# A change to a kernel

A Trainium2 kernel in Tile. Each change is traced through the code before it is run; then its result is given, and at the end why.

## The inputs

From the reference program:

~~~python
D_MODEL = 1024
BATCH = 1
SEQ = 512
DEPTH = 1
HEAD_DIM = 64
N_FOX_HEADS = 8
N_SB_HEADS = 8
FOX_WIDTH = N_FOX_HEADS * HEAD_DIM
SB_WIDTH = N_SB_HEADS * HEAD_DIM
IN_COLS = 3 * FOX_WIDTH + N_FOX_HEADS + 3 * SB_WIDTH + 2 * D_MODEL
D_FF = 2816
CONV_WIDTH = 3
Q_BLOCK = 128
LN_EPS = 1e-5
N_MOD = 6
DEEPNORM_ALPHA = (2.0 * DEPTH) ** 0.25
DEEPNORM_BETA = (8.0 * DEPTH) ** -0.25
ATTN_SCALE = HEAD_DIM ** -0.5
kernel_name = "fox_stickbreak_gated_hybrid_deepnorm_adaln"
_drawn_inputs = setup_inputs
def setup_inputs(seed: int = 0) -> dict:
    key = jax.random.key(seed)
    ks = jax.random.split(key, 17)
    f32 = jnp.float32
    d = D_MODEL
    nrm = lambda k, shape, s: jax.random.normal(k, shape, f32) * s
    return {
        "x": nrm(ks[0], (BATCH, SEQ, d), 1.0),
        "c": nrm(ks[1], (BATCH, d), 1.0),
        "w_ada": nrm(ks[2], (d, N_MOD * d), 0.1 * d ** -0.5),
        "b_ada": nrm(ks[3], (N_MOD * d,), 0.01),
        "w_in": nrm(ks[4], (d, IN_COLS), d ** -0.5),
        "b_forget": jnp.linspace(1.0, 5.0, N_FOX_HEADS, dtype=f32) + nrm(ks[5], (N_FOX_HEADS,), 0.1),
        "w_fox_proj": nrm(ks[6], (FOX_WIDTH, d), FOX_WIDTH ** -0.5),
        "w_sb_proj": nrm(ks[7], (SB_WIDTH, d), SB_WIDTH ** -0.5),
        "w_o": nrm(ks[8], (d, d), DEEPNORM_BETA * d ** -0.5),
        "ln1_g": 1.0 + nrm(ks[9], (d,), 0.02),
        "ln1_b": nrm(ks[10], (d,), 0.02),
        "w_up": nrm(ks[11], (d, 2 * D_FF), d ** -0.5),
        "conv_w": nrm(ks[12], (CONV_WIDTH, 2 * D_FF), CONV_WIDTH ** -0.5),
        "conv_b": nrm(ks[13], (2 * D_FF,), 0.01),
        "w_down": nrm(ks[14], (D_FF, d), DEEPNORM_BETA * D_FF ** -0.5),
        "ln2_g": 1.0 + nrm(ks[15], (d,), 0.02),
        "ln2_b": nrm(ks[16], (d,), 0.02),
    }
def setup_inputs(seed=0):
    import zlib
    import numpy as np
    out = dict(_drawn_inputs(seed))
    spreads = {}
    factors = {'b_ada': 6.635,
     'ln1_g': 2.728,
     'ln1_b': 2.798,
     'conv_b': 8.0,
     'ln2_g': 2.859,
     'ln2_b': 2.858}
    for name, (base, spread) in spreads.items():
        noise = np.random.default_rng([zlib.crc32(name.encode()), seed]).standard_normal(out[name].shape)
        drawn = base * np.exp(spread * noise) if base else spread * noise
        out[name] = __import__('jax').numpy.asarray(drawn.astype(out[name].dtype))
    for name, factor in factors.items():
        out[name] = (out[name] * factor).astype(out[name].dtype)
    return out
~~~

## The kernel

This version passes the check below. Parts that the changes do not touch are left out, as marked.

~~~python
from contextlib import ExitStack
import concourse.bass as bass
import concourse.tile as tile
from concourse import mybir
from concourse.masks import make_identity
from concourse._compat import with_exitstack
F32 = mybir.dt.float32
F32R = mybir.dt.float32r
BF16 = mybir.dt.bfloat16
AF = mybir.ActivationFunctionType
ALU = mybir.AluOpType
AX = mybir.AxisListType
PSUM = bass.MemoryType.PSUM
P = 128
T = 512
D = 1024
KT = D // P
NB = T // P
DFF = 2816
FT = DFF // P
FP = FT // 2
H = T // 2
NH = 8
ALPHA = 2.0 ** 0.25
EPS = 1e-5
NEG = -1.0e30
W1C = 904
NG = 5
PAIRS = [(1, p) for p in range(4)] + [(0, p) for p in range(4)]
TILES = [(c, p) for p in range(1, 8) for c in "qk"]
TILES += [("sb", j) for j in range(NG, KT)] + [("fox", j) for j in range(KT)]
NZ = 58
LOADS = 5
WBUFS = 3
AHEAD = 2
NSPLIT = 3
LATE = 8
ROWS = (3, 4)
EARLY = 2
GS = 7
SS = 10
GTILES = (3, 5, 7, 8, 12, 16, 20, 24)
WARM = 5, 3, 1
CUT = 5
FILL = (15, 18, 18), (11, 11, 11)
@with_exitstack
def layer_kernel(ctx: ExitStack, tc: tile.TileContext, out, xT, x, c8, wa0, wa1, bcol, w1, wct, wv, bf,
                 wp, wo, lncol, lnrow, wup, cwb, wdp):
    nc = tc.nc
    ctx.enter_context(tc.manual_schedule(engines={nc.sync.engine}))
    V, S, G, PE = nc.vector, nc.scalar, nc.gpsimd, nc.tensor
    cons = ctx.enter_context(tc.tile_pool(name="cons", bufs=1))
    t13 = [tc.dram_tile([P, 1024], F32, name=f"t13_{p}") for p in range(FP)]
    wgt = [tc.dram_tile([P, 512], F32, name=f"wgt_{q}") for q in range(FP)]
    t24 = tc.dram_tile([P, 1024], F32, name="t24")
    grow = [tc.dram_tile([1, D], F32, name=f"grow{i}") for i in range(2)]
    st1 = ExitStack()
    stg = ctx.enter_context(tc.tile_pool(name="stg", bufs=1))
    pp = ctx.enter_context(tc.tile_pool(name="pp", bufs=8, space=PSUM))
    zp = ctx.enter_context(tc.tile_pool(name="zp", bufs=1))
    pre = st1.enter_context(tc.tile_pool(name="pre", bufs=1))
    st0 = ExitStack()
    early = st0.enter_context(tc.tile_pool(name="early", bufs=1))
    cnt, state = [0], {"load": 0, "proc": 0}
    def nm(s):
        cnt[0] += 1
        return f"{s}_{cnt[0]}"
    def bank():
        return pp.tile([P, 512], F32, name=nm("ps"), tag="ps")
    def paced(start, after):
        d = mybir.DependencyInfo(mybir.DependencyClass.Sync, mybir.DependencyReason.DATA)
        tc.add_manual_dep(start.ins, after.ins.name, d, reason="paced")
    def const(shape, dt, s):
        return cons.tile(shape, dt, name=s, tag=s)
    def fl(ap):
        return ap.bitcast(F32)
    def hi_of(o, i, scale=1.0):
        S.activation(o, i, AF.Copy, scale=scale)
    def lo_of(o, i, hi):
        state["read"] = V.tensor_tensor(o, i, fl(hi), ALU.subtract)
        return state["read"]
    def preset(shape, dt, s):
        return pre.tile(shape, dt, name=s, tag=s)
    cbc = preset([P, D], F32, "cbc")
    crow = early.tile([P, P], F32, name="crow", tag="crow")
    c8s = early.tile([KT, P], F32, name="c8s", tag="c8s")
# ... lines 87 to 89 left out
    warm = early.tile([P, 512], BF16, name="warm", tag="warm")
# ... lines 91 to 93 left out
    sel = early.tile([P, KT], BF16, name="sel", tag="sel")
# ... lines 95 to 100 left out
    s3 = early.tile([P, KT], F32, name="s3", tag="s3")
    V.tensor_tensor(s3, ident[:, 0:KT], ident[:, 32:40], ALU.add)
    s = V.tensor_tensor(sel, s3, ident[:, 64:72], ALU.add)
    def top_half(ap):
        return ap.bitcast(BF16).rearrange("p (c t) -> p c t", t=2)[:, :, 1]
# ... lines 106 to 117 left out
    G.affine_select(tri, tri, pattern=[[-1, P]], compare_op=ALU.is_ge, fill=NEG, base=0, channel_multiplier=1)
# ... lines 119 to 128 left out
    def z(dt, s, shape=(P, 512)):
        return zp.tile(list(shape), dt, name=nm(s), tag="z", bufs=NZ)
    def mm3(ps, wh, wl, ah, al, first, last):
        PE.matmul(ps, wh, ah, start=first, stop=False)
        PE.matmul(ps, wh, al, start=False, stop=False)
        return PE.matmul(ps, wl, ah, start=False, stop=last)
    reads, held, pins, convs = [], [], {}, []
    items, depth = [], [LOADS - 1]
    def add_item(src, proc, cols=1024):
        items.append([src, proc, cols, None, None])
        return len(items) - 1
    def weights(i, ahead=AHEAD):
        while state["load"] < min(len(items), i + depth[0]):
            it = items[state["load"]]
            if it[2] == 512:
                late = state.get("late")
                it[3] = late.tile([P, 512], F32, name=nm("rl"), tag="rl", bufs=4) if late else z(F32, "rs")
            else:
                it[3] = stg.tile([P, 1024], F32, name=nm("raw"), tag="raw", bufs=LOADS)
            c = 0
            for src in it[0] if isinstance(it[0], list) else [it[0]]:
                w = src.shape[-1]
                d = nc.sync.dma_start(it[3][:, c : c + w], src)
                c += w
                if depth[0] < LOADS and state["load"] >= depth[0]:
                    if reads[state["load"] - depth[0]] is None:
                        release()
                    paced(d, reads[state["load"] - depth[0]])
            if len(it) > 5:
                G.dma_start(it[3], it[5], accum_op=ALU.add)
            state["load"] += 1
            while state["proc"] <= state["load"] - depth[0]:
                process()
        while state["proc"] < min(len(items), i + 1 + ahead):
            process()
        return items[i][4]
    def release():
        while held:
            k = held.pop(0)
            with tc.issue_after(state["read"].ins):
                items[k][1](items[k][3])
            reads[k] = state["read"]
    def process():
        it = items[state["proc"]]
        if state["proc"] in pins:
            state["lopin"] = pins[state["proc"]]()
        if getattr(it[1], "late", False):
            held.append(state["proc"])
            state["proc"] += 1
            reads.append(None)
            return
        if state["proc"] < EARLY:
            with tc.issue_after(state["k" if state["proc"] else "after"].ins):
                it[4] = it[1](it[3])
        else:
            it[4] = it[1](it[3])
        state["proc"] += 1
        reads.append(state["read"])
        release()
    def split_proc(r, cols=1024):
        h = stg.tile([P, 1024], F32R, name=nm("wh"), tag="wh", bufs=WBUFS)
        l = stg.tile([P, 1024], F32R, name=nm("wl"), tag="wl", bufs=WBUFS)
        state["hi"] = S.activation(h[:, 0:cols], r[:, 0:cols], AF.Copy)
        lo_of(l[:, 0:cols], r[:, 0:cols], h[:, 0:cols])
        return h, l
# ... lines 194 to 196 left out
    fpad = early.tile([P, KT, P], F32R, name="fpad", tag="fpad")
    with tc.issue_after(g.ins):
        G.memset(fl(fpad), 0.0)
    def heat(n):
        return [PE.matmul(grp[5], warm[:, 0:P], warm, start=True, stop=True) for _ in range(n)]
# ... lines 202 to 205 left out
    with tc.issue_after(m.ins):
        heat(WARM[1])
    def mod_sum(w, col, wt, c, e, by=None):
        o = modr[:, w, col, e : e + 1]
        state["read"] = V.scalar_tensor_tensor(wt[:, c], wt[:, c], 1.0, cbc[:, c] if by is None else by, ALU.mult, ALU.mult, accum_out=o)
        return state["read"]
    def mod_col(w, col, wt):
        mod_sum(w, col, wt, slice(0, D), 0)
        b, o = bcols[:, w, col : col + 1], modc[:, w, col : col + 1]
        return V.tensor_tensor(o, modr[:, w, col, 0:1], b, ALU.add)
    x0 = early.tile([P, 512], F32, name="x0", tag="x0")
    def first_load(j):
        wa = [early.tile([P, D], F32, name=nm("wa"), tag="wa", bufs=5) for _ in range(2)]
        r = stg.tile([P, 1024], F32, name=nm("raw"), tag="raw", bufs=LOADS)
# ... lines 220 to 257 left out
    def first_split(j):
        r = pend[j][2]
        h = stg.tile([P, 1024], F32R, name=nm("wh"), tag="wh", bufs=WBUFS)
        l = stg.tile([P, 1024], F32R, name=nm("wl"), tag="wl", bufs=WBUFS)
        if j:
            hi_of(h[:, 0:W1C], r[:, 0:W1C])
        else:
            state["h"] = S.activation(h[:, 0:384], r[:, 0:384], AF.Copy)
        pend[j][2:] = [h, l, r]
    def first_pad(j):
        h, l, r = pend[j][2:]
        if j == 0:
            c = slice(384, W1C)
            lo_of(l[:, c], r[:, c], h[:, c])
        f = slice(W1C - NH, W1C)
        hi_of(fpad[:, j, 0:NH], r[:, f])
        state["after"] = lo_of(fpad[:, j, 64 : 64 + NH], r[:, f], h[:, f])
# ... lines 275 to 307 left out
    def first_ops(j, g):
        h, l = pend[j][2:4]
        a, b = uh[j], ul[j]
        if g == 7:
            return [(fpad[:, j, :], a), (fpad[:, j, :], b)]
        c = slice(g * P, (g + 1) * P)
        return [(h[:, c], a), (l[:, c], a), (h[:, c], b)]
    def first_mm(j, gs):
        ops = [(g, n, m) for g in gs for n, m in enumerate(first_ops(j, g))]
        if j < KT - 1:
            rank = (0, 2, 4, 1, 3, 5)
            ops.sort(key=(lambda o: rank[o[1]] + 3 * (o[0] > 2) if o[0] < 5 else o[1] + 3 * (o[0] == 7)) if j == 0 else lambda o: o[1] + 3 * (o[0] == 7))
        for g, n, (w, u) in ops:
            PE.matmul(grp[g], w, u, start=j == 0 and n == 0, stop=j == KT - 1 and n == (1 if g == 7 else 2))
# ... lines 322 to 344 left out
    att = st2.enter_context(tc.tile_pool(name="att", bufs=1, reuse_waits="tile"))
    OFS = ((0, 0), (2, 0), (0, 128), (1, 0))
    SEG = (((0, 128), (128, 512)), ((0, 512),), ((0, 256),))
    ptc = [[att.tile([P, 384], F32R, name=f"ptc{i}{e}", tag=f"ptc{i}{e}") for e in range(2)] for i in range(2)]
    s2t = [att.tile([P, 512], F32R, name=f"s2_{i}", tag=f"s2_{i}") for i in range(4)]
    m2t = [att.tile([P, 512], F32R, name=f"m2_{i}", tag=f"m2_{i}") for i in range(4)]
# ... lines 351 to 354 left out
    chi = att.tile([NH, 2, 512], F32R, name="chi", tag="chi")
    fq = [z(F32, "fq", (NH, 512)) for i in range(2)]
    def forget_evac():
        S.activation(fq[0], grp[7][64 : 64 + NH, :], AF.Copy)
        V.scalar_tensor_tensor(fq[1], grp[7][0:NH, :], bfs, fq[0], ALU.add, ALU.add)
    def forget(after):
        with tc.issue_after(after.ins):
            S.activation(fq[0], fq[1], AF.Abs)
# ... lines 363 to 373 left out
    def decay_rows(h):
        n = slot_free(idx(0, h))
        if h < 4:
            G.memset(fl(m2t[n][64:68, :]), 1.0)
        G.dma_start(s2t[n][66:68, :], chi[h : h + 1, :, :])
        G.dma_start(m2t[n][64:66, :], chi[h : h + 1, :, :])
# ... lines 380 to 382 left out
    def slot_free(n):
        assert n < 4 or n - 4 in scored
        return n % 4
    def idx(br, h):
        return h if br == 1 else NH + h
# ... lines 388 to 419 left out
    def v_evac(br, j, half, ps):
        vv = z(F32R, "vv")
        v3 = vv.rearrange("s (p q d) -> s p q d", q=4, d=64)
        p3 = ps[:, half * 256 : (half + 1) * 256].rearrange("s (p q d) -> s p q d", q=2, d=64)
        hi_of(v3[:, :, 0::3, :], p3)
        lo_of(v3[:, :, 1:3, :], p3, v3[:, :, 0::3, :])
        vt[(br, j, half)] = vv
    def v_part(br, h, j):
        o = ((h // 2) % 2) * 256 + (h % 2) * P
        return vt[(br, j, h // 4)][:, o : o + P]
    vbk, vfi = {}, []
    def v_proc(r):
        h, l = split_proc(r)
        items[vfi[0]].append(state["hi"])
        return h, l
    def vgroup(br, q, n):
        if q == 0:
            vbk[br] = [bank() for _ in range(NB)]
        ps = vbk[br]
# ... lines 439 to 442 left out
        for k, j in kj:
# ... lines 444 to 448 left out
            if k == KT - 1:
                for half in range(2):
                    v_evac(br, j, half, ps[j])
            yield 3
    def proj(n, after):
        ps = bank()
        h, l = weights(n)
        for k in range(KT):
            c = slice(k * P, (k + 1) * P)
            mm3(ps, h[:, c], l[:, c], uh[k], ul[k], k == 0, k == KT - 1)
            yield 3
        after(ps)
    def stage_a(br, h):
        d = hd[(br, h)]
        bk = [bank(), bank(), bank()]
        def scores(i):
            b, o = OFS[i]
            w = (i + 1) * P
            tb = slice(i * P, (i + 1) * P)
            PE.matmul(bk[b][:, o : o + w], d["s1"][:, tb], d["m1"][:, 0:w], start=True, stop=False)
            PE.matmul(bk[b][:, o : o + w], d["s2"][:, tb], d["m2"][:, 0:w], start=False, stop=True)
        for i in (0, 2, 1, 3):
            scores(i)
        pt = [z(F32, "pt"), z(F32, "pt"), z(F32, "pt")]
        if br == 0:
            sm = att.tile([P, 12], F32, name=nm("sm"), tag="sm", bufs=3)
            for i in (0, 2, 1, 3):
                b, o = OFS[i]
                c = slice(o, o + (i + 1) * P)
                n, m = pt[b][:, c], mska[:, (3 - i) * P : 512]
                V.tensor_tensor_reduce(n, bk[b][:, c], m, -1.0, -NEG, ALU.add, ALU.min, sm[:, i : i + 1])
                S.activation(n, n, AF.Exp, scale=-1.0, bias=sm[:, i : i + 1], accum_out=sm[:, 4 + i : 5 + i])
            V.reciprocal(sm[:, 8:12], sm[:, 4:8])
            for i in (0, 2, 1, 3):
                b, o = OFS[i]
                c = slice(o, o + (i + 1) * P)
                V.tensor_scalar_mul(pt[b][:, c], pt[b][:, c], sm[:, 8 + i : 9 + i])
        else:
            for b in (0, 2, 1):
                w = SEG[b][-1][1]
                om = z(F32, "om")
                S.activation(om[:, 0:w], bk[b][:, 0:w], AF.Sigmoid, scale=-1.0)
                d["last"] = S.activation(pt[b][:, 0:w], bk[b][:, 0:w], AF.Sigmoid)
                G.memset(pt[b][:, SEG[b][0][1] - 1 : w : 384], 0.0)
                for s, e in SEG[b]:
                    d0 = om[:, s + 1 : e][:, ::-1]
                    V.tensor_tensor_scan(d0, d0, dg[:, 513 - (e - s) : 512][:, ::-1], 0.0, ALU.mult, ALU.max)
                    G.tensor_tensor(pt[b][:, s : e - 1], pt[b][:, s : e - 1], om[:, s + 1 : e], ALU.mult)
        d["pt"] = pt
        scored.add(idx(br, h))
        if br == 0 and h + 4 < NH:
            decay_rows(h + 4)
        if br == 1 and h >= 4 and gated:
            decay_rows(h - 4)
    TRL = (((0, 0), (0, 1), (0, 2), (0, 3)), ((1, 1), (1, 2), (1, 3)), ((3, 3), (2, 2), (2, 3)))
# ... lines 504 to 522 left out
    AVL = ((0, 0, 0, 0, 512), (1, 1, 0, 128, 384), (2, 2, 128, 256, 256), (3, 2, 0, 384, 128))
# ... lines 524 to 526 left out
        ps = bank()
        for a, src in enumerate((d["ph"], d["pl"])):
# ... lines 529 to 541 left out
    gt = [None, None]
    def ada_proc(n):
        def f(r):
            with tc.issue_after(state["turn" if n >= 24 else "read"].ins):
                mod_sum((4, 2, 3, 5)[n // 8], n % 8, r, slice(0, D), 0)
        f.late = n < 24
        return f
    def ada_done(n):
        weights(n, 0)
        release()
        yield 0
    def gate_rows(n, eng):
        i, j0, j1 = ((0, 0, KT), (1, 4, KT), (1, 0, 4))[n]
        if gt[i] is None:
            gt[i] = cons.tile([P, D], F32, name=f"gt{i}", tag="gt")
# ... lines 557 to 560 left out
        for b in range(4):
            eng.dma_start(row[:, b, :], t[32 * b : 32 * b + j1 - j0, :])
        yield 0
        eng.dma_start(gt[i][:, c], grow[i][:, c].broadcast_to([P, (j1 - j0) * P]))
        yield 0
    sg, ma, wps = {}, {}, {}
    def gate_after(br, j):
        def f(ps):
            sg[(br, j)] = z(F32, "sg")
            S.activation(sg[(br, j)], ps, AF.Sigmoid)
        return f
    def bproj(br, j, n, after):
        ps = bank()
        h, l = weights(n)
        for q in range(4):
            c = slice(((j % 2) * 4 + q) * P, ((j % 2) * 4 + q + 1) * P)
            mm3(ps, h[:, c], l[:, c], yh[(br, q)], yl[(br, q)], q == 0, q == 3)
            yield 3
        m = sg.pop((br, j))
        V.tensor_tensor(m, ps, m, ALU.mult)
        after(m)
    woh, wol = [], []
    def wo_proc(r):
        V.tensor_tensor(r, r, gt[0], ALU.mult)
        h = [z(F32R, "woh") for _ in range(2)]
        l = [z(F32R, "wol") for _ in range(2)]
        for e in range(2):
            c = slice(e * 512, (e + 1) * 512)
            hi_of(h[e], r[:, c])
            lo_of(l[e], r[:, c], h[e])
        woh.append(h)
        wol.append(l)
    def wdc_proc(r):
        h = [z(F32R, "wdh") for _ in range(2)]
        l = [z(F32R, "wdl") for _ in range(2)]
        for e in range(2):
            c = slice(e * 512, (e + 1) * 512)
            state["last"] = S.activation(h[e], r[:, c], AF.Copy)
            lo_of(l[e], r[:, c], h[e])
        return h, l
    def split_cols(cols):
        def f(r):
            return split_proc(r, cols)
        return f
    stream, sums = [], []
    adas = [0]
    skip = [0]
    def add_ada(n=1):
        for _ in range(n):
            if skip[0]:
                skip[0] -= 1
            elif adas[0] < 24:
                add_item(wa1[adas[0]], ada_proc(adas[0]))
                adas[0] += 1
                if adas[0] == 8:
                    stream.append((ada_done, (len(items) - 1,)))
                    sums.append([len(stream) + 3, (0, G)])
    marks = {}
    seq = PAIRS
    def add_proj(n, after):
        stream.append((proj, (add_item(wct[TILES.index(n)], split_proc), after)))
        flush_sum(len(stream))
    def flush_sum(n):
        if sums and n >= sums[0][0]:
            stream.append((gate_rows, sums.pop(0)[1]))
    wpi = {}
    def add_bproj(br, j, after):
        if j % 2 == 0:
            wpi[br] = add_item(wp[br, j // 2], split_proc)
        stream.append((bproj, (br, j, wpi[br], after)))
    def add_pair(p):
        br, pr = seq[p]
        for c, ev in (("q", q_evac), ("k", k_evac)):
            if (c, p) in TILES:
                add_proj((c, p), lambda ps, ev=ev: ev(br, pr, ps))
                marks[(p, c)] = len(stream)
                add_ada(p > 1)
    def add_values(br, ada):
        for j in range(4):
            late = br == 0 and j == 2
            n = add_item(wv[br, j], v_proc if late else split_proc)
            if late:
                vfi.append(n)
            stream.append((vgroup, (br, j, n)))
            add_ada(ada)
    def add_gate(br, j):
        add_proj(("sb" if br == 1 else "fox", j), gate_after(br, j))
        add_ada()
    gb = list(range(NG, KT))
    add_pair(1)
    add_values(1, 1)
    marks["v1"] = len(stream)
    add_pair(2)
    add_gate(1, gb.pop(0))
    add_pair(3)
    add_gate(1, gb.pop(0))
    add_pair(4)
    marks["vf"] = len(stream) + 2
    add_values(0, 0)
    add_gate(1, gb.pop(0))
    add_pair(5)
    marks["y1"] = len(stream)
    bj = list(range(KT))
    for p, nb in (6, 3), (7, 5):
        add_pair(p)
        for _ in range(nb):
            j = bj.pop(0)
            add_bproj(1, j, lambda m, j=j: ma.__setitem__(j, m))
    mh, ml = [], []
    def merge(j):
        def f(m):
            V.tensor_tensor(m, m, ma[j], ALU.add)
            a, b = z(F32R, "mh"), z(F32R, "ml")
            hi_of(a, m)
            lo_of(b, m, a)
            mh.append(a)
            ml.append(b)
        return f
    wos = [0]
    def add_wo():
        if wos[0] < KT:
            add_item(wo[wos[0]], wo_proc)
            wos[0] += 1
    for j in range(3):
        add_gate(0, j)
    marks["y0"] = len(stream)
    flush_sum(1 << 30)
    for j in range(KT):
        add_bproj(0, j, merge(j))
        if j < 5:
            add_wo()
        if j + 3 < KT:
            add_gate(0, j + 3)
    skip[0] = 0
    add_ada(24 - adas[0])
    while wos[0] < KT:
        add_wo()
    last_wo = len(items) - 1
    cur = {"n": 0, "g": None}
    lim = [0]
    def fill(n):
        while n > 0:
            if cur["g"] is None:
                if cur["n"] >= lim[0]:
                    return
                f, a = stream[cur["n"]]
                cur["g"] = f(*a)
            try:
                n -= next(cur["g"])
            except StopIteration:
                cur["g"] = None
                cur["n"] += 1
    def fill_to(mark):
        while cur["n"] < mark:
            fill(3)
# ... lines 716 to 730 left out
    last = hd[heads[1]]['last']
# ... lines 732 to 756 left out
    depth[0] = LOADS
    st2.close()
    st1.close()
    lnp = ctx.enter_context(tc.tile_pool(name="lnp", bufs=1))
    st3 = ExitStack()
    u2p = st3.enter_context(tc.tile_pool(name="u2p", bufs=1, reuse_waits="tile"))
    u2h = u2p.tile([P, KT, 512], F32R, name="u2h", tag="u2h")
    u2l = u2p.tile([P, KT, 512], F32R, name="u2l", tag="u2l")
# ... lines 765 to 774 left out
    def ln_stats(st):
        mv = cons.tile([P, 8], F32, name=nm("mv"), tag="mv", bufs=2)
        V.bn_aggr(mv[:, 0:2], st)
        v, s, y, t = mv[:, 2:3], mv[:, 3:4], mv[:, 4:5], mv[:, 5:6]
        S.activation(s, mv[:, 1:2], AF.Sqrt, bias=epsc)
        V.tensor_scalar_add(v, mv[:, 1:2], EPS)
        V.reciprocal(y, s)
        V.scalar_tensor_tensor(t, y, y, v, ALU.mult, ALU.mult)
        V.scalar_tensor_tensor(y, t, -3.0, y, ALU.add, ALU.mult)
        return mv[:, 0:1], y
    def ln_row(n):
        t = [z(F32, "lnr") for _ in range(2)]
        for e in range(2):
            nc.sync.dma_start(t[e], lnrow[n : n + 1, e * 512 : (e + 1) * 512].broadcast_to([P, 512]))
        if n % 2 == 0:
            for e in range(2):
                S.activation(t[e], t[e], AF.Copy, scale=-0.5 * ALPHA)
        else:
            for e in range(2):
                S.activation(t[e], t[e], AF.Copy, scale=ALPHA)
        return t
    cw = const([P, 2 * FT, 4], F32, "cw")
    nc.sync.dma_start(cw, cwb)
    x1 = []
    lnr = []
    o_st = {}
    def o_mm(i, ks):
        tb = slice(i * P, (i + 1) * P)
        if i not in o_st:
            xn = [z(F32, "xn") for _ in range(2)]
            for e in range(2):
                nc.sync.dma_start(xn[e], x[tb, e * 512 : (e + 1) * 512])
            o_st[i] = xn, [bank(), bank()]
        ps2 = o_st[i][1]
        for e in range(2):
            for k in ks:
                PE.matmul(ps2[e], mh[k][:, tb], woh[k][e], start=k == 0, stop=False)
                PE.matmul(ps2[e], mh[k][:, tb], wol[k][e], start=False, stop=False)
                PE.matmul(ps2[e], ml[k][:, tb], woh[k][e], start=False, stop=k == KT - 1)
    def o_norm(i):
        xn, ps2 = o_st.pop(i)
        st = cons.tile([P, 2, 6], F32, name=nm("st"), tag="st", bufs=2)
        for e in range(2):
            ps = ps2[e]
            V.scalar_tensor_tensor(xn[e], xn[e], ALPHA, ps, ALU.mult, ALU.add)
            V.bn_stats(st[:, e, :], xn[e])
        mu, rs = ln_stats(st)
        for e in range(2):
            V.tensor_scalar(xn[e], xn[e], mu, rs, ALU.subtract, ALU.mult)
        x1.append(xn)
    def o_turn(i):
        tb = slice(i * P, (i + 1) * P)
        xn = x1[i]
        pts = [bank(), bank()]
        ufs = [z(F32, "uf2"), z(F32, "uf2")]
        for e in range(2):
            for q in range(4):
                PE.transpose(pts[e][:, q * P : (q + 1) * P], xn[e][:, q * P : (q + 1) * P], ident)
        for q in range(4):
            c = slice(q * P, (q + 1) * P)
            S.activation(ufs[0][:, c], pts[0][:, c], AF.Identity, bias=bm[:, q : q + 1], scale=gm[:, q : q + 1])
            V.tensor_scalar(ufs[1][:, c], pts[1][:, c], gm[:, q + 4 : q + 5], bm[:, q + 4 : q + 5], ALU.mult, ALU.add)
        for e in range(2):
            uf = ufs[e].rearrange("p (a b) -> p a b", b=P)
            hi_of(u2h[:, 4 * e : 4 * e + 4, tb], uf)
            state["turn"] = lo_of(u2l[:, 4 * e : 4 * e + 4, tb], uf, u2h[:, 4 * e : 4 * e + 4, tb])
    def o_x1(i, e):
        if not lnr:
            lnr.extend([ln_row(0), ln_row(1)])
        V.tensor_tensor(x1[i][e], x1[i][e], lnr[0][e], ALU.mult)
        V.tensor_tensor(x1[i][e], x1[i][e], lnr[1][e], ALU.add)
    def raw_proc(r):
        return r
    def halves_proc(r):
        h, l = z(F32R, "wdh"), z(F32R, "wdl")
        hi_of(h, r[:, 0:512])
        pin = state.pop("lopin", None)
        if pin:
            with tc.issue_after(pin.ins):
                lo_of(l, r[:, 0:512], h)
        else:
            lo_of(l, r[:, 0:512], h)
        return h, l
    def pair_proc(p):
        def f(r):
            b = items[pi[p][0]][4]
            if p > 1:
                g = z(F32, "wg")
                V.tensor_tensor(g, r[:, 0:512], gt[1][:, 512:1024], ALU.mult)
            V.tensor_tensor(r[:, 0:512], r[:, 0:512], b[:, 0:512], ALU.add)
            V.tensor_tensor(r[:, 512:1024], r[:, 512:1024], r[:, 0:512], ALU.add)
            w = wdc_proc(r)
            if p > 1:
                V.tensor_tensor(b[:, 0:512], b[:, 0:512], gt[1][:, 512:1024], ALU.mult)
            with tc.issue_after(state["last"].ins):
                S.dma_start(t13[p], b)
                if p > 1:
                    S.dma_start(wgt[p], g)
            return w
        return f
    def last_sums(r):
        t1, t3, b22 = [items[k][4] for k in li[0:3]]
        g = z(F32, "wg")
        V.tensor_tensor(g, b22, gt[1][:, 512:1024], ALU.mult)
        V.tensor_tensor(b22, b22, t1, ALU.add)
        V.tensor_tensor(r, r, b22, ALU.add)
        V.tensor_tensor(t1, t1, gt[1][:, 512:1024], ALU.mult)
        with tc.issue_after(state["last"].ins):
            for d, t in ((t13[FP - 1][:, 512:1024], t3), (wgt[FP - 1], g), (t24[:, 0:512], b22), (t24[:, 512:1024], r), (t13[FP - 1][:, 0:512], t1)):
                G.dma_start(d, t)
    def scale_proc(dst):
        def f(r):
            V.tensor_tensor(r, r, gt[1][:, 512:1024], ALU.mult)
            G.dma_start(dst, r)
        return f
    wui, pi, wai, li = [], [[] for _ in range(FP)], {}, []
    def add_pair_items(p):
        pi[p].append(add_item(wdp[p][:, 0:1024], raw_proc))
        items[-1].append(wdp[p][:, 512:1536])
        pi[p].append(add_item(wdp[p][:, 0:512], halves_proc))
    def add_pair_sums(p):
        pi[p].append(add_item(wdp[p][:, 1024:2048], pair_proc(p)))
# ... lines 897 to 918 left out
    def add_late():
        if len(cli) < LATE:
            cli.append(add_item(wgt[FP - LATE + len(cli)], halves_proc, 512))
    def add_two(n, src, p, end):
        ws = [src(q) for q in range(p, min(p + 2, end))]
        n.append(add_item(ws, split_cols(512 * len(ws))))
# ... lines 925 to 940 left out
    def up_mm(ps, h, l, ts):
        for k in range(KT):
            c = slice(k * P, (k + 1) * P)
            m = mm3(ps[:, ts], h[:, c], l[:, c], u2h[:, k, ts], u2l[:, k, ts], k == 0, k == KT - 1)
        return m
    for ks in (range(CUT), range(CUT, KT)):
        for i in range(2):
            o_mm(i, ks)
            if ks[-1] == KT - 1:
                o_norm(i)
    for i in range(2, NB):
        o_mm(i, range(KT))
        o_norm(i)
        for t in ((0, 1), (2,))[i - 2]:
            o_turn(t)
    weights(wui[0], 0)
    bks = [bank() for n in range(NSPLIT)]
    for n in range(NSPLIT):
        wt = weights(wui[n], 1 if n + 1 < NSPLIT else 0)
        up_mm(bks[n], wt[0], wt[1], slice(0, 256))
        if n == NSPLIT - 2:
            o_turn(3)
    hs, ops, s4s = [], [], []
    lo, hi = slice(0, H), slice(H, T)
    top = [slice(i * P, (i + 1) * P) for i in range(2)]
    bot = [slice(H + i * P, H + (i + 1) * P) for i in range(2)]
    def halves(a):
        t = z(F32R, "hv")
        hi_of(t[:, lo], a)
        lo_of(t[:, hi], a, t[:, lo])
        return t
    def ready(p):
        ops[p][2] = [halves(ops[p][2][:, c]) for c in (lo, hi)]
    def blocks(e, o):
# ... lines 975 to 977 left out
        s4 = s4s[-1][:, lo if len(ops) % 2 == 0 else hi]
# ... lines 979 to 995 left out
        yield
    def product(ps, ah, al, bh, bl, first, last, onto=False):
        PE.matmul(ps, ah, bh, start=first, stop=False, skip_group_check=onto)
        PE.matmul(ps, ah, bl, start=False, stop=False, skip_group_check=onto)
        return PE.matmul(ps, al, bh, start=False, stop=last, skip_group_check=onto)
# ... lines 1001 to 1008 left out
        ends = p == 0, p == FP - 1
# ... lines 1010 to 1017 left out
    for n in range(2 * FT):
# ... lines 1019 to 1037 left out
        if n == 24:
            for i in range(2):
                lnr2.append(lnp.tile([P, D], F32, name=f"ln2_{i}", tag=f"ln2_{i}"))
# ... lines 1041 to 1047 left out
        S.activation(t, ps, AF.Identity, bias=cw[:, n, 3:4], scale=cw[:, n, 2:3])
# ... lines 1049 to 1064 left out
    fin = ctx.enter_context(tc.tile_pool(name="fin", bufs=1, reuse_waits="tile"))
    def fine(s):
        return fin.tile([P, 512], F32, name=nm(s), tag="fz", bufs=10)
# ... lines 1068 to 1070 left out
    def half(w, e):
        return [t[:, e * 512 : (e + 1) * 512] for t in w]
    def fold(i, e, t, src, op=ALU.add):
        V.tensor_tensor(t, src, (g0, g1)[e], ALU.mult)
        V.tensor_tensor(r[i][e], r[i][e], t, op)
    def stat_tile():
        return cons.tile([P, 3, 6], F32, name=nm("st"), tag="st3", bufs=2)
    def tail(i, st, pieces, eng):
        tb = slice(i * P, (i + 1) * P)
        mu, rs = ln_stats(st[:, 0 : len(pieces), :])
        for e, c0, c1 in pieces:
            c = slice(e * 512 + c0, e * 512 + c1)
            v = r[i][e][:, c0:c1]
            V.scalar_tensor_tensor(v, v, mu, lnr[0][:, c], ALU.subtract, ALU.mult)
        for e, c0, c1 in pieces:
            c = slice(e * 512 + c0, e * 512 + c1)
            v = r[i][e][:, c0:c1]
            V.scalar_tensor_tensor(v, v, rs, lnr[1][:, c], ALU.mult, ALU.add)
            eng.dma_start(out[tb, c], v)
    p1, u2, q1, u3, tm = [[fine(n) for _ in range(2)] for n in ("p1", "u2", "q1", "u3", "tm")]
    def phase(ps, idx, end, take, mark, fresh=True):
        for n, k in enumerate(idx):
            w = weights(k)
            ts = [(a, p, take(p)) for a, p in enumerate(range(2 * n, min(end, 2 * n + 2)))]
            ops_in = [(i, t) for i in range(2) for t in ts] if n == 0 else [(i, t) for t in ts for i in range(2)]
            for i, (a, p, t) in ops_in:
                product(ps[i], t[:, top[i]], t[:, bot[i]], *half(w, a), fresh and p == 0, p == FP - 1, not fresh)
            mark(n)
    def g_part(c):
        def f(p):
            t = ops[p][2][c]
            ops[p][2][c] = None
            return t
        return f
# ... lines 1105 to 1120 left out
    def v_mark(n):
        for p in range(max(SS, 2 * n), min(FP, 2 * n + 2)):
            ops[p][3] = halves(ops[p][3])
        if n in (0, 1):
            for a, b, c in zip((u3, q1)[n], (u2, u3)[n], (Z, Z2)[n]):
                V.tensor_tensor(a, b, c, ALU.add)
        if n in (2, 3):
            fold(n - 2, 0, q1[n - 2], q1[n - 2])
        if n in (4, 5):
            fold(n - 4, 1, u3[n - 4], u3[n - 4], ALU.subtract)
    def first_rows(i):
        st = stat_tile()
        for e in range(2):
            V.bn_stats(st[:, e, :], r[i][e])
        tb = slice(i * P, (i + 1) * P)
        mu, rs = ln_stats(st[:, 0:2, :])
        for e in range(2):
            c, v = slice(e * 512, (e + 1) * 512), r[i][e]
            V.scalar_tensor_tensor(v, v, mu, lnr[0][:, c], ALU.subtract, ALU.mult)
            S.activation(v, v, AF.Copy, scale=rs)
            G.dma_start(out[tb, c], v, accum_op=ALU.add)
    def x_mark(n):
        if n in ROWS:
            i = ROWS.index(n)
            V.tensor_tensor(r[i][1], r[i][1], W1[i], ALU.subtract)
            first_rows(i)
    Y, Z2, P1 = yz
    lnr = lnr2
    Z = [bank() for _ in range(2)]
# ... lines 1150 to 1153 left out
    sts = [cons.tile([P, 3, 6], F32, name=nm("st"), tag="st4", bufs=2) for _ in range(2)]
    def w_mark(n):
        if n == 0:
            for i in range(2):
                fold(2 + i, 0, p1[i], P1[i])
                V.bn_stats(sts[i][:, 0, :], r[2 + i][0])
# ... lines 1160 to 1179 left out
def _pack(inputs):
# ... lines 1181 to 1195 left out
    def col(kind, n):
        if kind in ("sb", "fox"):
            return (4104 if kind == "sb" else 3080) + n * P
        br, p = PAIRS[n]
        return 1544 * br + 512 * "qkv".index(kind) + p * P
    first = [w_in[:, s : s + P] for s in [col("q", 0), col("k", 0)] + [col("sb", j) for j in range(NG)]]
    cols = np.concatenate(first + [w_in[:, 1536:1544]], axis=1)
    r["w1"] = c(cols.reshape(KT, P, W1C))
    wv = np.stack([w_in[:, 1024:1536], w_in[:, 2568:3080]])
    r["wv"] = c(wv.reshape(2, 4, 2, P, 512).transpose(0, 1, 3, 2, 4).reshape(2, 4, P, D))
    starts = [col(*t) for t in TILES]
    r["wct"] = c(np.stack([w_in[:, s : s + P].reshape(KT, P, P).transpose(1, 0, 2).reshape(P, D) for s in starts]))
    r["bf"] = c(a["b_forget"].reshape(NH, 1))
    wpj = np.stack([a["w_fox_proj"], a["w_sb_proj"]]).reshape(2, 4, P, 4, 2, P)
    r["wp"] = c(wpj.transpose(0, 3, 2, 4, 1, 5).reshape(2, 4, P, D))
    r["wo"] = c(a["w_o"].reshape(KT, P, D))
    r["lncol"] = c(np.stack([a["ln1_g"].reshape(KT, P), a["ln1_b"].reshape(KT, P)]).transpose(2, 0, 1))
    r["lnrow"] = c(np.stack([a["ln1_g"], a["ln1_b"], a["ln2_g"], a["ln2_b"]]))
    wu = a["w_up"].reshape(KT, P, 2, FT, P)
    r["wup"] = c(wu.transpose(3, 2, 1, 0, 4).reshape(2 * FT, P, D))
    cwb = np.concatenate([a["conv_w"], a["conv_b"][None]], axis=0).reshape(4, 2, FT, P)
    r["cwb"] = c(cwb.transpose(3, 2, 1, 0).reshape(P, 2 * FT, 4))
    wd = a["w_down"].reshape(FP, 2, P, 2, 512)
    b11, b12, b21, b22 = [wd[:, m, :, n] for m in range(2) for n in range(2)]
    r["wdp"] = c(np.concatenate([b11, b12, b22, b21], axis=2))
    return r
_NAMES = ["xT", "x", "c8", "wa0", "wa1", "bcol", "w1", "wct", "wv", "bf", "wp", "wo", "lncol", "lnrow",
          "wup", "cwb", "wdp"]
def kernel(**inputs):
# ... lines 1225 to 1230 left out
    for n in _NAMES:
        v = packed[n]
        arrays[f"in_{n}"] = v
        args.append(nc.dram_tensor(f"in_{n}", v.shape, mybir.dt.from_np(v.dtype), kind="ExternalInput").ap())
    o = nc.dram_tensor("out_0", (T, D), F32, kind="ExternalOutput").ap()
# ... lines 1236 to 1240 left out
~~~

## The check

Each version is built for the chip and then run in the instruction-level simulator with its race detector on. The run must end, and the outputs must be finite and agree with the reference within bounds. A version can fail by a data race, a semaphore race, a deadlock, NaN or inf, wrong values, a read of memory that it has not written, or a refusal by the build. The simulator fills memory that was never written with NaN and refuses most reads of bytes that still belong to an earlier tile. Tile gives a tile its slot at its first write; tiles of one tag take their slots in the order in which the code first writes them, while other ready work may be reordered; a deadlock over slots is found when the kernel is built. The race detector takes semaphore waits and drains, with what follows from them, as order. Queue order serves between TensorE's matmuls and transposes, except in the row-tile case below; on another engine it does not order a compute instruction's write after an earlier compute instruction's read, whatever the distance. It also counts as data races, when nothing orders them, two engines on one PSUM bank and 32-partition quadrant, reads included; two matmuls from different row tiles of one tiling mode into one bank and quadrant; and two Pool instructions in which different Q7 cores both read or both write the same 16 partitions, the cores being counted from each operand's start partition. A wait on an engine's compute instruction covers its earlier compute instructions. Most reads of SBUF or PSUM bytes last written under another tensor's name are refused, padding included.

## Change 1, to the kernel above

~~~diff
--- before.py
+++ after.py
@@ -41,7 +41,7 @@
 SS = 10
 GTILES = (3, 5, 7, 8, 12, 16, 20, 24)
 WARM = 5, 3, 1
-CUT = 5
+JO = (0, 4, 1, 5, 2, 6, 3, 7)
 FILL = (15, 18, 18), (11, 11, 11)
 @with_exitstack
 def layer_kernel(ctx: ExitStack, tc: tile.TileContext, out, xT, x, c8, wa0, wa1, bcol, w1, wct, wv, bf,
@@ -53,6 +53,8 @@
     t13 = [tc.dram_tile([P, 1024], F32, name=f"t13_{p}") for p in range(FP)]
     wgt = [tc.dram_tile([P, 512], F32, name=f"wgt_{q}") for q in range(FP)]
     t24 = tc.dram_tile([P, 1024], F32, name="t24")
+    swo = [tc.dram_tile([P, 2048], F32, name=f"swo_{p}") for p in range(4)]
+    two = [tc.dram_tile([P, 2048], F32, name=f"two_{p}") for p in range(4)]
     grow = [tc.dram_tile([1, D], F32, name=f"grow{i}") for i in range(2)]
     st1 = ExitStack()
     stg = ctx.enter_context(tc.tile_pool(name="stg", bufs=1))
@@ -133,7 +135,7 @@
         PE.matmul(ps, wh, al, start=False, stop=False)
         return PE.matmul(ps, wl, ah, start=False, stop=last)
     reads, held, pins, convs = [], [], {}, []
-    items, depth = [], [LOADS - 1]
+    items, depth, ring, live = [], [LOADS - 1], {}, set()
     def add_item(src, proc, cols=1024):
         items.append([src, proc, cols, None, None])
         return len(items) - 1
@@ -160,8 +162,15 @@
             while state["proc"] <= state["load"] - depth[0]:
                 process()
         while state["proc"] < min(len(items), i + 1 + ahead):
+            if state["proc"] > i and state["proc"] in ring and len(live) == WBUFS:
+                break
             process()
         return items[i][4]
+    def used(i):
+        if i in ring:
+            ring[i] -= 1
+            if ring[i] == 0:
+                live.remove(i)
     def release():
         while held:
             k = held.pop(0)
@@ -170,6 +179,8 @@
             reads[k] = state["read"]
     def process():
         it = items[state["proc"]]
+        if state["proc"] in ring:
+            live.add(state["proc"])
         if state["proc"] in pins:
             state["lopin"] = pins[state["proc"]]()
         if getattr(it[1], "late", False):
@@ -457,6 +468,7 @@
             c = slice(k * P, (k + 1) * P)
             mm3(ps, h[:, c], l[:, c], uh[k], ul[k], k == 0, k == KT - 1)
             yield 3
+        used(n)
         after(ps)
     def stage_a(br, h):
         d = hd[(br, h)]
@@ -569,27 +581,50 @@
             sg[(br, j)] = z(F32, "sg")
             S.activation(sg[(br, j)], ps, AF.Sigmoid)
         return f
-    def bproj(br, j, n, after):
+    def bproj(br, j, n, after, b):
         ps = bank()
         h, l = weights(n)
         for q in range(4):
-            c = slice(((j % 2) * 4 + q) * P, ((j % 2) * 4 + q + 1) * P)
+            c = slice((b * 4 + q) * P, (b * 4 + q + 1) * P)
             mm3(ps, h[:, c], l[:, c], yh[(br, q)], yl[(br, q)], q == 0, q == 3)
             yield 3
+        used(n)
         m = sg.pop((br, j))
         V.tensor_tensor(m, ps, m, ALU.mult)
         after(m)
-    woh, wol = [], []
-    def wo_proc(r):
-        V.tensor_tensor(r, r, gt[0], ALU.mult)
-        h = [z(F32R, "woh") for _ in range(2)]
-        l = [z(F32R, "wol") for _ in range(2)]
-        for e in range(2):
-            c = slice(e * 512, (e + 1) * 512)
-            hi_of(h[e], r[:, c])
-            lo_of(l[e], r[:, c], h[e])
-        woh.append(h)
-        wol.append(l)
+    woh, wol = {}, {}
+    def scale_a(p):
+        def f(r):
+            G.tensor_tensor(r, r, gt[0], ALU.mult)
+            G.dma_start(swo[p][:, 0:1024], r)
+            return r
+        return f
+    def scale_b(p, k):
+        def f(r):
+            a, lo, hi = items[k][4], slice(0, 512), slice(512, 1024)
+            G.tensor_tensor(r[:, lo], r[:, lo], gt[0][:, hi], ALU.mult)
+            G.tensor_tensor(r[:, hi], r[:, hi], gt[0][:, lo], ALU.mult)
+            G.dma_start(swo[p][:, 1024:2048], r)
+            G.tensor_tensor(a[:, lo], a[:, lo], a[:, hi], ALU.add)
+            G.tensor_tensor(a[:, hi], a[:, hi], r[:, lo], ALU.add)
+            G.dma_start(two[p][:, 1024:2048], a)
+            G.tensor_tensor(r[:, lo], r[:, lo], a[:, lo], ALU.add)
+            G.tensor_tensor(r[:, hi], r[:, hi], r[:, lo], ALU.add)
+            G.dma_start(two[p][:, 0:1024], r)
+        return f
+    def add_scale(p):
+        add_item(wo[p][:, 0:1024], scale_a(p))
+        add_item(wo[p][:, 1024:2048], scale_b(p, len(items) - 1))
+    def wo_proc(k, order):
+        def f(r):
+            h, l = [None, None], [None, None]
+            for n, c in enumerate(order):
+                s = slice(n * 512, (n + 1) * 512)
+                h[c], l[c] = z(F32R, "woh"), z(F32R, "wol")
+                hi_of(h[c], r[:, s])
+                lo_of(l[c], r[:, s], h[c])
+            woh[k], wol[k] = h, l
+        return f
     def wdc_proc(r):
         h = [z(F32R, "wdh") for _ in range(2)]
         l = [z(F32R, "wdl") for _ in range(2)]
@@ -617,17 +652,22 @@
                     sums.append([len(stream) + 3, (0, G)])
     marks = {}
     seq = PAIRS
+    def add_ring(src, users=1):
+        n = add_item(src, split_proc)
+        ring[n] = users
+        return n
     def add_proj(n, after):
-        stream.append((proj, (add_item(wct[TILES.index(n)], split_proc), after)))
+        w = wct[TILES.index(n)]
+        stream.append((proj, (add_ring(w), after)))
         flush_sum(len(stream))
     def flush_sum(n):
         if sums and n >= sums[0][0]:
             stream.append((gate_rows, sums.pop(0)[1]))
     wpi = {}
-    def add_bproj(br, j, after):
-        if j % 2 == 0:
-            wpi[br] = add_item(wp[br, j // 2], split_proc)
-        stream.append((bproj, (br, j, wpi[br], after)))
+    def add_bproj(br, n, after):
+        if n % 2 == 0:
+            wpi[br] = add_ring(wp[br, n // 2], 2)
+        stream.append((bproj, (br, JO[n] if br == 0 else n, wpi[br], after, n % 2)))
     def add_pair(p):
         br, pr = seq[p]
         for c, ev in (("q", q_evac), ("k", k_evac)):
@@ -663,39 +703,124 @@
     bj = list(range(KT))
     for p, nb in (6, 3), (7, 5):
         add_pair(p)
+        add_scale(p - 6)
         for _ in range(nb):
             j = bj.pop(0)
             add_bproj(1, j, lambda m, j=j: ma.__setitem__(j, m))
-    mh, ml = [], []
+    mh, ml, mraw, so, ob, s4 = {}, {}, {}, {}, [], []
+    b0, b1 = slice(0, P), slice(P, 2 * P)
     def merge(j):
         def f(m):
             V.tensor_tensor(m, m, ma[j], ALU.add)
-            a, b = z(F32R, "mh"), z(F32R, "ml")
-            hi_of(a, m)
-            lo_of(b, m, a)
-            mh.append(a)
-            ml.append(b)
+            mh[j], ml[j] = z(F32R, "mh"), z(F32R, "ml")
+            hi_of(mh[j], m)
+            lo_of(ml[j], m, mh[j])
+            mraw[j] = m
+            if j >= 4:
+                wo_sums(j - 4)
         return f
-    wos = [0]
-    def add_wo():
-        if wos[0] < KT:
-            add_item(wo[wos[0]], wo_proc)
-            wos[0] += 1
-    for j in range(3):
-        add_gate(0, j)
+    def wo_sums(p):
+        a, o = mraw.pop(p), mraw.pop(p + 4)
+        s, h, l = z(F32, "os"), z(F32R, "oh"), z(F32R, "ol")
+        c = [slice(q * P, (q + 1) * P) for q in range(4)]
+        V.tensor_tensor(s[:, c[0]], a[:, b1], a[:, b0], ALU.subtract)
+        V.tensor_tensor(s[:, c[1]], o[:, b0], a[:, b0], ALU.subtract)
+        V.tensor_tensor(s[:, c[2]], s[:, c[1]], a[:, b1], ALU.add)
+        V.tensor_tensor(s[:, c[3]], s[:, c[2]], o[:, b1], ALU.subtract)
+        if p == 0:
+            s4.extend([z(F32R, "s4h"), z(F32R, "s4l")])
+        n = slice(0, 3 * P)
+        hi_of(h[:, n], s[:, n])
+        lo_of(l[:, n], s[:, n], h[:, n])
+        hi_of(s4[0][:, c[p]], s[:, c[3]])
+        lo_of(s4[1][:, c[p]], s[:, c[3]], s4[0][:, c[p]])
+        so[p] = [(h[:, q], l[:, q]) for q in c[0:3]] + [(s4[0][:, c[p]], s4[1][:, c[p]])]
+    def wo_mm(ps, a, b, first, last, onto=False):
+        PE.matmul(ps, a[0], b[0], start=first, stop=False, skip_group_check=onto)
+        PE.matmul(ps, a[0], b[1], start=False, stop=False, skip_group_check=onto)
+        PE.matmul(ps, a[1], b[0], start=False, stop=last, skip_group_check=onto)
+    def wo_five(p, ta, tb):
+        if p == 0:
+            ob.extend(bank() for _ in range(5))
+        lo, hi, ends = slice(0, 512), slice(512, 1024), (p == 0, p == 3)
+        h, l = weights(ta, 3)
+        pa, y, z2, zz, w = ob
+        todo = [(y, so[p][2], (h[:, lo], l[:, lo])), (z2, (mh[p + 4][:, b0], ml[p + 4][:, b0]), (h[:, hi], l[:, hi])),
+                (pa, (mh[p][:, b1], ml[p][:, b1]), (woh[p][0], wol[p][0]))]
+        for n in (0, 1, 2) if p < 3 else (0, 2, 1):
+            wo_mm(*todo[n], *ends)
+            yield 3
+        used(ta)
+        h, l = weights(tb, 3)
+        for ps, a, c in ((zz, 0, hi), (w, 1, lo)):
+            wo_mm(ps, so[p][a], (h[:, c], l[:, c]), *ends)
+            yield 3
+        used(tb)
+    def add_five(p):
+        ta, tb = add_ring(two[p][:, 0:1024]), add_ring(two[p][:, 1024:2048])
+        stream.append((wo_five, (p, ta, tb)))
+    def add_wo(p, n):
+        add_item(swo[p][:, n * 1024 : (n + 1) * 1024], wo_proc(p + 4 * n, ((0, 1), (1, 0))[n]))
+    xab = []
+    def first_rows0():
+        xab.append(o_rows(0))
+        yield 0
+    def rest(i, ks):
+        o_mm(i, ks)
+        yield 0
+    for n in range(3):
+        add_gate(0, JO[n])
+        if n:
+            add_scale(n + 1)
     marks["y0"] = len(stream)
     flush_sum(1 << 30)
-    for j in range(KT):
-        add_bproj(0, j, merge(j))
-        if j < 5:
-            add_wo()
-        if j + 3 < KT:
-            add_gate(0, j + 3)
+    def add_b(n):
+        add_bproj(0, n, merge(JO[n]))
+    def add_g(n):
+        add_gate(0, JO[n])
     skip[0] = 0
+    add_b(0)
+    add_g(3)
+    add_wo(0, 0)
+    add_b(1)
+    add_g(4)
+    add_five(0)
+    add_b(2)
+    add_wo(1, 0)
+    add_g(5)
+    add_b(3)
+    add_g(6)
+    add_five(1)
+    add_wo(2, 0)
+    add_g(7)
     add_ada(24 - adas[0])
-    while wos[0] < KT:
-        add_wo()
+    add_b(4)
+    add_wo(3, 0)
+    add_b(5)
+    add_wo(0, 1)
+    add_b(6)
+    add_wo(1, 1)
+    add_b(7)
+    add_five(2)
+    add_wo(2, 1)
+    stream.append((rest, (2, range(3))))
+    stream.append((first_rows0, ()))
+    add_five(3)
+    add_wo(3, 1)
     last_wo = len(items) - 1
+    o_st = {}
+    def o_rows(i):
+        xn = [z(F32, "xn") for _ in range(2)]
+        for e in range(2):
+            nc.sync.dma_start(xn[e], x[i * P : (i + 1) * P, e * 512 : (e + 1) * 512])
+        return xn
+    def o_mm(i, ks):
+        tb = slice(i * P, (i + 1) * P)
+        if i not in o_st:
+            o_st[i] = [bank(), bank()]
+        for e in range(2):
+            for k in ks:
+                wo_mm(o_st[i][e], (mh[k][:, tb], ml[k][:, tb]), (woh[k][e], wol[k][e]), k == 0, k == KT - 1)
     cur = {"n": 0, "g": None}
     lim = [0]
     def fill(n):
@@ -797,26 +922,13 @@
     nc.sync.dma_start(cw, cwb)
     x1 = []
     lnr = []
-    o_st = {}
-    def o_mm(i, ks):
-        tb = slice(i * P, (i + 1) * P)
-        if i not in o_st:
-            xn = [z(F32, "xn") for _ in range(2)]
+    def o_norm(i, xn=None):
+        st = cons.tile([P, 2, 6], F32, name=nm("st"), tag="st", bufs=2)
+        if xn is None:
+            ps2, xn = o_st.pop(i), o_rows(i)
             for e in range(2):
-                nc.sync.dma_start(xn[e], x[tb, e * 512 : (e + 1) * 512])
-            o_st[i] = xn, [bank(), bank()]
-        ps2 = o_st[i][1]
+                V.scalar_tensor_tensor(xn[e], xn[e], ALPHA, ps2[e], ALU.mult, ALU.add)
         for e in range(2):
-            for k in ks:
-                PE.matmul(ps2[e], mh[k][:, tb], woh[k][e], start=k == 0, stop=False)
-                PE.matmul(ps2[e], mh[k][:, tb], wol[k][e], start=False, stop=False)
-                PE.matmul(ps2[e], ml[k][:, tb], woh[k][e], start=False, stop=k == KT - 1)
-    def o_norm(i):
-        xn, ps2 = o_st.pop(i)
-        st = cons.tile([P, 2, 6], F32, name=nm("st"), tag="st", bufs=2)
-        for e in range(2):
-            ps = ps2[e]
-            V.scalar_tensor_tensor(xn[e], xn[e], ALPHA, ps, ALU.mult, ALU.add)
             V.bn_stats(st[:, e, :], xn[e])
         mu, rs = ln_stats(st)
         for e in range(2):
@@ -943,13 +1055,30 @@
             c = slice(k * P, (k + 1) * P)
             m = mm3(ps[:, ts], h[:, c], l[:, c], u2h[:, k, ts], u2l[:, k, ts], k == 0, k == KT - 1)
         return m
-    for ks in (range(CUT), range(CUT, KT)):
-        for i in range(2):
-            o_mm(i, ks)
-            if ks[-1] == KT - 1:
-                o_norm(i)
+    xa, xb = xab[0], o_rows(1)
+    pa, y, z2, zz, w = ob
+    pu = stg.tile([P, 1024], F32, name="pu", tag="wh", bufs=WBUFS)
+    u3 = stg.tile([P, 1024], F32, name="u3", tag="wl", bufs=WBUFS)[:, 0:512]
+    p1, u2 = pu[:, 0:512], pu[:, 512:1024]
+    S.activation(p1, pa, AF.Copy)
+    V.tensor_tensor(u2, p1, y, ALU.subtract)
+    V.tensor_tensor(u3, u2, zz, ALU.add)
+    V.scalar_tensor_tensor(xa[0], xa[0], ALPHA, z2, ALU.mult, ALU.add)
+    V.scalar_tensor_tensor(xa[1], xa[1], ALPHA, u3, ALU.mult, ALU.subtract)
+    V.tensor_tensor(xa[0], xa[0], u3, ALU.add)
+    V.tensor_tensor(xa[1], xa[1], w, ALU.subtract)
+    o_norm(0, xa)
+    V.scalar_tensor_tensor(xb[1], xb[1], ALPHA, u2, ALU.mult, ALU.subtract)
+    o_mm(2, range(3, 4))
+    for k in range(4):
+        wo_mm(pa, (mh[k + 4][:, b1], ml[k + 4][:, b1]), (woh[k + 4][0], wol[k + 4][0]), False, k == 3, True)
+    for k in range(4):
+        wo_mm(w, so[k][3], (woh[k + 4][1], wol[k + 4][1]), False, k == 3, True)
+    V.scalar_tensor_tensor(xb[0], xb[0], ALPHA, pa, ALU.mult, ALU.add)
+    V.tensor_tensor(xb[1], xb[1], w, ALU.subtract)
+    o_norm(1, xb)
     for i in range(2, NB):
-        o_mm(i, range(KT))
+        o_mm(i, range(4 if i == 2 else 0, KT))
         o_norm(i)
         for t in ((0, 1), (2,))[i - 2]:
             o_turn(t)
@@ -1206,9 +1335,11 @@
     starts = [col(*t) for t in TILES]
     r["wct"] = c(np.stack([w_in[:, s : s + P].reshape(KT, P, P).transpose(1, 0, 2).reshape(P, D) for s in starts]))
     r["bf"] = c(a["b_forget"].reshape(NH, 1))
-    wpj = np.stack([a["w_fox_proj"], a["w_sb_proj"]]).reshape(2, 4, P, 4, 2, P)
+    perm = a["w_fox_proj"].reshape(4 * P, KT, P)[:, list(JO)].reshape(4 * P, D)
+    wpj = np.stack([perm, a["w_sb_proj"]]).reshape(2, 4, P, 4, 2, P)
     r["wp"] = c(wpj.transpose(0, 3, 2, 4, 1, 5).reshape(2, 4, P, D))
-    r["wo"] = c(a["w_o"].reshape(KT, P, D))
+    w4 = a["w_o"].reshape(2, 4, P, 2, 512)
+    r["wo"] = c(np.concatenate([w4[0, :, :, 0], w4[0, :, :, 1], w4[1, :, :, 1], w4[1, :, :, 0]], axis=2))
     r["lncol"] = c(np.stack([a["ln1_g"].reshape(KT, P), a["ln1_b"].reshape(KT, P)]).transpose(2, 0, 1))
     r["lnrow"] = c(np.stack([a["ln1_g"], a["ln1_b"], a["ln2_g"], a["ln2_b"]]))
     wu = a["w_up"].reshape(KT, P, 2, FT, P)
~~~

### Trace

1. Hunks in order.
- `JO` replaces `CUT`. DRAM tiles `swo`, `two` [128,2048] ×4 are added.
- `ring`/`live`/`used` bound the lookahead into tags `wh`/`wl` (3 slots).
- `bproj` takes block parity `b`; `scale_a`/`scale_b` work on Pool in `raw` tiles; `wo_proc` reads from `swo`.
- `wo_sums` adds z tiles `os`,`oh`,`ol`,`s4h`,`s4l`; `wo_five` holds 5 PSUM banks; the stream is reordered; `o_rows` is added and `o_mm` moves up.
- The first 256 rows are combined from five banks, with `pu`, `u3` in `wh`/`wl`. `_pack` permutes fox columns and repacks `w_o`.

2. Packing. `w4[kh,p,:,nh]` concatenates to B11|B12|B22|B21, 2048 columns. `scale_a` multiplies B11|B12 by `gt[0]`. `scale_b` multiplies the low half by `gt[0][:, hi]` (B22) and the high half by `lo` (B21), both correct. `wo_proc` with order (1,0) puts B22 in `woh[p+4][1]` and B21 in `[0]`, as `o_mm` expects.

3. Sums. `a` becomes B11+B12 | B12+B22; then `r` becomes B11+B12+B22 | the sum of all four. On the other side `a[:, b0]`=A11, `a[:, b1]`=A21, `o[:, b0]`=A12, `o[:, b1]`=A22. So s0=A21−A11, s1=A12−A11, s2=s1+A21, s3=s2−A22.

4. Are the products right? y=s2(B11+B12+B22), z2=A12·(all), pa=A21B11, zz=s0(B12+B22), w=s1(B11+B12). u2=pa−y, and u3=u2+zz=A11B11−A12(B11+B12+B22). z2+u3=A11B11+A12B21. −u3−w=A11B12+A12B22. pa+A22B21 is the lower left. With w+s3·B22, −u2−w has A11 and A12 cancel and leaves A21B12+A22B22. All four blocks are right, and ALPHA multiplies each x once.

5. Permutation. Fox columns go by `JO`; `wp[0, n//2]`, block `n % 2`, holds column block `JO[n]`. `add_bproj` passes `JO[n]` as j, the gate is `add_gate(0, JO[n])`, and `ma[j]` is keyed by natural j. Consistent. `mh` as a dict avoids the changed order.

6. Python order. Could `gt[0]` be None when `scale_a` runs? Adas: 4 from values, 2 from pair 2, 1 from its gate, and the eighth after pair 3's q. `sums` then fires three entries later, at pair 4's q. `add_scale(0)` comes after pair 6 and lookahead is short, so `gate_rows` has run. Closed.

7. `so[0]` exists after `add_b(1)` (JO 4), `so[1]` after b3, `so[2]` after b5, `so[3]` after b7; the fives follow them. `woh[p]` items precede each `ta`, and items are processed in index order. `rest` needs `woh[0..2]`, processed before `five(2)`'s `ta`, and `mh[0..2]`. The last item, `wo(3,1)`, is reached by `weights(tb, 3)` since it is `tb`+1. Closed inside the printed code.

8. Raw ring of 5. Item k of `scale_a` is still written by `scale_b`. Load k+5 under depth 4 comes after `proc` is at least k+2, so `scale_b` is already written down. `G.dma_start(swo...)` reads `r` before `a[:, lo]` is overwritten; `a` is the same tile, so the tracked read gives the wait. The pacing dependency points to an older V instruction, hence no cycle.

9. DRAM. `swo_3`/`two_3` are written by the scale items ahead of `wp` block 0; their readers are many items later, beyond the load window of four. Read-after-write is tracked on the DRAM tiles. Every column is written: swo 0:1024 and 1024:2048, two 1024:2048 and 0:1024.

10. Can `wh` deadlock? Items from b2 on: wp1, wo10, g5, g6, ta1, tb1. At g5, live is wp1, g5, g6, three, so ta1 breaks the loop. b3 uses wp1 a second time and removes it. At `weights(ta1, 3)`: ta1, tb1, wo20, g7 give three live. For pair 7, wp(j=2), q7, k7 are three, and wp(j=4) waits. The loop `proc <= load - depth` cannot pass i. Forced item i always finds older users finished. At five(3) only ta3, tb3 remain. `used` follows all matmuls on that tile. Closed.

11. z slots, 58. Assume `uh`/`ul` take 16, as their allocation is unseen. Before five(1): yh/yl 8, ma 4, sg 3, mh/ml 8, oh/ol 2, s4 2, woh 8, uh/ul 16 = 51; the wo20 lookahead gives 55. g7 frees 16. At b7: 8+2+16+2+2+24 = 54, with the three new sum tiles 57 even before yh is freed. At five(3): 16+2+2+2+32 = 54. For row 2: 16+32+4+2 = 54, then two `uf2`, 56. No count goes over 58, and the frees do not depend on a later z write.

12. PSUM. Five banks of `ob` leave three; gates and bprojs use one each and evacuate; `rest` takes two, total 7. `o_turn(0)`'s two banks come after the reads of y, z2, zz, which are freed. `o_mm(3)` follows `o_norm(2)`. No slot cycle in printed code.

13. Does the second accumulation onto pa and w work? `start=p == 0` occurs once per bank. The PSUM page of the Trainium skill says a matmul without the first flag adds where the written bit is set, and no other tile's first matmul enters these live banks. The reads `S.activation(p1, pa)` and `V.tensor_tensor(xa[1], xa[1], w, ...)` stand before the added matmuls, so write-after-read is tracked by tile, and the engines do not meet in one bank. `skip_group_check` is set on the reopened groups.

14. Operand rules. Each V instruction in the combination takes at most one PSUM input. Pool's new operands are all SBUF, starting at partition 0 with 128 partitions, so each core keeps its own 16 partitions. `oh`/`ol` are written over 384 columns and read over the same; `s4` columns c[p] are all written by p=3. `pu` and `u3` fit the 1024-column slot. They are written by `p1`, `u2`, `u3` before any read, and weights in those slots are spent after five(3).

15. Names. `p1`, `u2`, `u3` at layer level are reassigned later by the `fine` line, after their use here; `w`, `y`, `z2` are locals in the functions. `o_st` and `o_mm` exist before the stream runs. `xab[0]` is filled by `first_rows0`; the final drain of the stream is in omitted lines and was needed before as well. Its sync DMA waits on a z slot, free by step 11.

16. Weighing. No fault is found. The riskiest access is the reopened accumulation in `pa` and `w` while S and V have just read them; the tracked order of step 13 and `first` False close it. Slot pressure, at 57 of 58 at its tightest, is the residual doubt, with some lines left out. Forecast: it passes.

Verdict before the run: it passes the check (chance of passing: 77 in 100).

### Result

The version passed the check. It also gave the right result on a Trainium2 chip.

## Why change 1 passed

A near version deadlocked:

~~~text
DeadlockException: Deadlock detected!
Tile xn_740_3660 (needed by I-3662, InstDMACopy from kernel.py::805) is waiting for a slot of tag 'z' of pool 'zp' (bufs=58); all of that tag's slots are held by mh_601_3069, mh_611_3126, mh_645_3244, mh_654_3298, mh_690_3447, mh_693_3466, mh_710_3516, mh_713_3535, ml_602_3070, ml_612_3127, ml_646_3245, ml_655_3299, ml_691_3448, ml_694_3467, ml_711_3517, ml_714_3536, oh_614_3131, oh_657_3303, oh_696_3471, oh_716_3540, ol_615_3132, ol_658_3304, ol_697_3472, ol_717_3541, woh_605_3076, woh_607_3080, woh_636_3198, woh_638_3202, woh_667_3350, woh_669_3354, woh_679_3388, woh_681_3392, woh_686_3425,  [cut]
[cut]
~~~

From that version to this one (the hunks that bear on the fault; 4 others are left out):

~~~diff
--- before.py
+++ after.py
@@ -708,5 +708,5 @@
             j = bj.pop(0)
             add_bproj(1, j, lambda m, j=j: ma.__setitem__(j, m))
-    mh, ml, mraw, so, ob = {}, {}, {}, {}, []
+    mh, ml, mraw, so, ob, s4 = {}, {}, {}, {}, [], []
     b0, b1 = slice(0, P), slice(P, 2 * P)
     def merge(j):
@@ -728,7 +728,12 @@
         V.tensor_tensor(s[:, c[2]], s[:, c[1]], a[:, b1], ALU.add)
         V.tensor_tensor(s[:, c[3]], s[:, c[2]], o[:, b1], ALU.subtract)
-        hi_of(h, s)
-        lo_of(l, s, h)
-        so[p] = [(h[:, q], l[:, q]) for q in c]
+        if p == 0:
+            s4.extend([z(F32R, "s4h"), z(F32R, "s4l")])
+        n = slice(0, 3 * P)
+        hi_of(h[:, n], s[:, n])
+        lo_of(l[:, n], s[:, n], h[:, n])
+        hi_of(s4[0][:, c[p]], s[:, c[3]])
+        lo_of(s4[1][:, c[p]], s[:, c[3]], s4[0][:, c[p]])
+        so[p] = [(h[:, q], l[:, q]) for q in c[0:3]] + [(s4[0][:, c[p]], s4[1][:, c[p]])]
     def wo_mm(ps, a, b, first, last, onto=False):
         PE.matmul(ps, a[0], b[0], start=first, stop=False, skip_group_check=onto)
@@ -757,9 +762,13 @@
     def add_wo(p, n):
         add_item(swo[p][:, n * 1024 : (n + 1) * 1024], wo_proc(p + 4 * n, ((0, 1), (1, 0))[n]))
+    xab = []
+    def first_rows0():
+        xab.append(o_rows(0))
+        yield 0
     def rest(i, ks):
         o_mm(i, ks)
         yield 0
     for n in range(3):
-        add_gate(0, JO[n], n > 0)
+        add_gate(0, JO[n])
         if n:
             add_scale(n + 1)
@@ -796,4 +805,5 @@
     add_wo(2, 1)
     stream.append((rest, (2, range(3))))
+    stream.append((first_rows0, ()))
     add_five(3)
     add_wo(3, 1)
@@ -808,8 +818,8 @@
         tb = slice(i * P, (i + 1) * P)
         if i not in o_st:
-            o_st[i] = [bank(), bank()], o_rows(i)
+            o_st[i] = [bank(), bank()]
         for e in range(2):
             for k in ks:
-                wo_mm(o_st[i][0][e], (mh[k][:, tb], ml[k][:, tb]), (woh[k][e], wol[k][e]), k == 0, k == KT - 1)
+                wo_mm(o_st[i][e], (mh[k][:, tb], ml[k][:, tb]), (woh[k][e], wol[k][e]), k == 0, k == KT - 1)
     cur = {"n": 0, "g": None}
     lim = [0]
@@ -916,5 +926,5 @@
         st = cons.tile([P, 2, 6], F32, name=nm("st"), tag="st", bufs=2)
         if xn is None:
-            ps2, xn = o_st.pop(i)
+            ps2, xn = o_st.pop(i), o_rows(i)
             for e in range(2):
                 V.scalar_tensor_tensor(xn[e], xn[e], ALPHA, ps2[e], ALU.mult, ALU.add)
@@ -1046,7 +1056,9 @@
             m = mm3(ps[:, ts], h[:, c], l[:, c], u2h[:, k, ts], u2l[:, k, ts], k == 0, k == KT - 1)
         return m
-    xa, xb = o_rows(0), o_rows(1)
+    xa, xb = xab[0], o_rows(1)
     pa, y, z2, zz, w = ob
-    p1, u2, u3 = [z(F32, s) for s in ("op1", "ou2", "ou3")]
+    pu = stg.tile([P, 1024], F32, name="pu", tag="wh", bufs=WBUFS)
+    u3 = stg.tile([P, 1024], F32, name="u3", tag="wl", bufs=WBUFS)[:, 0:512]
+    p1, u2 = pu[:, 0:512], pu[:, 512:1024]
     S.activation(p1, pa, AF.Copy)
     V.tensor_tensor(u2, p1, y, ALU.subtract)
~~~

Tag `z` with its 58 slots is the tightest place. In the near version `oh`/`ol` carried four column blocks. The fourth block feeds the late `so[k][3]` matmuls, so all four pairs stayed live, as the message's four `oh` and four `ol` show. `o_mm` also took row tiles with `o_st[i] = [bank(), bank()], o_rows(i)`, so block 2's pair was held early. Counted from the code: 16 `mh`/`ml`, 8 `oh`/`ol`, 32 `woh`/`wol` and 2 `xn` make 58. The refused `xn_740_3660` is then likely block 0's first row tile (the holder list is cut). The matmuls that last read these holders come behind the combination, which itself needs that row tile.

The passing code keeps only `s4` past `wo_five` (2 slots instead of 8), fetches rows in `o_norm`, and allocates block 0's rows in `first_rows0` before `add_five(3)`. With the last `woh`/`wol` the count is 16+2+2+32+2 = 54. It falls to 52 once the last `oh`/`ol` is freed, and `xb` makes 54. `pu` and `u3` sit in `wh`/`wl`, so no third group of `z` tiles is asked for.

The rule, a tile waits while every slot of its tag is held, comes from the message.

The trace in hindsight. Step 11 decided it: it counts the `z` slots at five(3) as 54 and for row 2 as 54, then 56, and both recount. Step 11 rests on an assumption, "Assume `uh`/`ul` take 16", and step 15 on left-out lines for the stream's drain. The pass settles both doubts for this build, along with the reopened accumulation of step 13, whose algebra in step 4 also recounts. The near version's margin was likely lost at the row tiles after the stream, where step 11 counts 54 to 56 for this version, below its own 57 at b7.

To carry over. When a change keeps operands for matmuls issued after a stream, count the slots of their tag at each allocation ahead of those matmuls, including tiles kept alive by one late-used column block.
